# A change to a kernel

A Trainium2 kernel in Tile. Each change is traced through the code before it is run; then its result is given, and at the end why.

## The inputs

From the reference program:

~~~python
D_MODEL = 1024
BATCH = 1
SEQ = 256
DEPTH = 1
GRID_W = 64
CTX_LEN = 256
EPS = 1e-6
ROPE_THETA = 10000.0
Q_BLOCK = 128
DIFF_HEADS = 4
DIFF_HEAD_DIM = 64
DIFF_V_DIM = 2 * DIFF_HEAD_DIM
DIFF_WIDTH = DIFF_HEADS * DIFF_V_DIM
DIFF_SCALE = DIFF_HEAD_DIM ** -0.5
MLA_HEADS = 4
MLA_NOPE = 128
MLA_ROPE = 64
MLA_V = 128
MLA_Q_RANK = 256
MLA_KV_RANK = 128
MLA_WIDTH = MLA_HEADS * MLA_V
MLA_SCALE = (MLA_NOPE + MLA_ROPE) ** -0.5
MIX_WIDTH = DIFF_WIDTH + MLA_WIDTH
ROPE_PAIRS = DIFF_HEAD_DIM // 4
IN_SPLITS = (DIFF_HEADS * 2 * DIFF_HEAD_DIM,
             DIFF_HEADS * 2 * DIFF_HEAD_DIM,
             DIFF_HEADS * DIFF_V_DIM,
             MLA_Q_RANK,
             MLA_KV_RANK,
             MLA_ROPE)
IN_COLS = sum(IN_SPLITS)
N_EXPERTS = 32
TOP_K = 4
D_FF = 1024
SWIGLU_LIMIT = 7.0
SWIGLU_ALPHA = 1.702
MOE_BLOCK = 128
PLE_DIM = 256
MIX_WIDTH_2 = D_MODEL
POOL_WIDTH = MIX_WIDTH_2 // 2
POOL_WINDOWS = (2, 4, 8, 16)
N_POOL_GROUPS = len(POOL_WINDOWS)
def setup_inputs(seed=0):
    out = dict(first_inputs(seed))
    for name, value in second_inputs(seed + 1).items():
        if name != "x":
            out[name + "_2"] = value
    return out
def setup_inputs(seed=0):
    import zlib
    import numpy as np
    out = dict(_drawn_inputs(seed))
    spreads = {}
    factors = {'attn_norm_w': 3.856,
     'q_norm_w': 8.0,
     'kv_norm_w': 8.0,
     'lambda_q1': 4.064,
     'lambda_q2': 64.0,
     'lambda_k2': 3.886,
     'subln_w': 12.773,
     'router_b': 26.702,
     'b1': 28.535,
     'b2': 35.641,
     'attn_sinks_2': 5.295,
     'ln1_b_2': 2.892,
     'ln2_b_2': 3.158,
     'b_ple_gate_2': 8.0,
     'ffn_norm_w': 4.26}
    for name, (base, spread) in spreads.items():
        noise = np.random.default_rng([zlib.crc32(name.encode()), seed]).standard_normal(out[name].shape)
        drawn = base * np.exp(spread * noise) if base else spread * noise
        out[name] = __import__('jax').numpy.asarray(drawn.astype(out[name].dtype))
    for name, factor in factors.items():
        out[name] = (out[name] * factor).astype(out[name].dtype)
    return out
~~~

## The kernel

This version passes the check below. Parts that the changes do not touch are left out, as marked.

~~~python
import math
from collections import deque
from contextlib import ExitStack
import numpy as np
import concourse.bass as bass
import concourse.tile as tile
from concourse import mybir
F32 = mybir.dt.float32
F32R = mybir.dt.float32r
BF16 = mybir.dt.bfloat16
I32 = mybir.dt.int32
U32 = mybir.dt.uint32
AF = mybir.ActivationFunctionType
OP = mybir.AluOpType
AX = mybir.AxisListType
PSUM = bass.MemoryType.PSUM
D = 1024
KT = 8
NE = 32
SLOTS = 64
EB = 2
WB = 7
TAIL = 5
NL = 5
R1, R2, R3, R4 = 5, 0, 4, 6
EPS = 1e-6
LN_EPS = 1e-5
ALPHA = 2.0 ** 0.25
DIFF_SCALE = 64 ** -0.5
MLA_SCALE = 192 ** -0.5
LAM_INIT = 0.8 - 0.6 * math.exp(-0.0)
SLOPES = [2.0 ** (-(h + 1)) for h in range(8)]
LAST = ("win2", "wout2", "ff1", "ff2", "gate")
WIN = ("cq", "dq0", "dq1", "dk0", "dk1", "dv0", "dv1")
# ... lines 35 to 41 stand in the diff
    kc[:, C_ID:C_ID + 128] = np.eye(128)
    kc[:, C_TRI:C_TRI + 128] = (p[:, None] < p[None, :])
    kc[:, C_IOTA:C_IOTA + 128] = (p % SLOTS)[None, :]
    n = 256
    row = np.repeat(np.arange(n // 64, dtype=np.float32), 64)
    col = np.tile(np.arange(64, dtype=np.float32), n // 64)
    inv = np.float32(10000.0) ** (-np.arange(16, dtype=np.float32) / np.float32(16))
    ang = np.stack([row[:, None] * inv, col[:, None] * inv], axis=1).astype(np.float32)
    cos, sin = np.cos(ang), np.sin(ang)
    c64 = np.stack([cos, cos], axis=2).reshape(n, 64)
    s64 = np.stack([-sin, sin], axis=2).reshape(n, 64)
    for t in range(2):
        kc[:, C_COS + 64 * t:C_COS + 64 * t + 64] = c64[128 * t:128 * t + 128]
        kc[:, C_SIN + 64 * t:C_SIN + 64 * t + 64] = s64[128 * t:128 * t + 128]
    dist = p[:, None] + 128 - np.arange(256)[None, :]
# ... lines 57 to 62 stand in the diff
        for t in range(256):
            lo = max(t + 1 - w, 0)
            a[t, lo:t + 1] = 1.0 / (t + 1 - lo)
            a[t, t] -= 1.0
        at = a.T
        pool[:, g, :256] = at[:128]
        pool[:, g, 256:] = at[128:, 128:]
    return kc, pool.reshape(128, 1536)
V = {}
_n = 0
for _k, _w in (("c", 8), ("cc", 8), ("bada", 48), ("anw", 8), ("fnw", 8), ("qnw", 2), ("kvw", 1), ("sub", 1),
               ("psc", 4), ("lam", 4), ("rb", 32), ("sink", 8), ("rw", 256)):
    V[_k] = (_n, _n + _w)
    _n += _w
V_N = _n
SHAPES = {
    "x": (256, D), "ctx": (256, D), "colv": (128, V_N), "kc": (128, C_N), "pool": (128, 1536),
    "ada": (D, 6 * D), "win": (7, 128, 2048), "wkr": (128, 1536), "wuq": (128, 1536), "wukv": (128, 1024),
    "wout": (D, D), "w1": (NE, D, 2 * D), "b1": (NE, 2 * D), "w2": (NE, D, D), "b2": (NE, D),
    "rows": (6, D), "win2": (5, 128, 2048), "wpool": (128, 512), "wout2": (D, D), "ff1": (16, 128, 2048),
    "ff2": (4 * D, D), "wple": (256, D), "pT": (128, 512), "wgate": (4, 128, 2048),
}
class Ring:
    def __init__(self, nc, chunks):
        self.nc, self.chunks = nc, chunks
        self.free, self.live = deque(), deque()
# ... lines 89 to 94 stand in the diff
            self.short.add(pool)
        for _ in range(n):
# ... lines 97 to 111 stand in the diff
                dst = dst.rearrange("p (a b) -> p a b", a=shape[0])
            elif len(shape) == 3:
                dst = dst.rearrange("p (a b c) -> p a b c", a=shape[0], b=shape[1])
            if len(shape) == 3:
                for a in range(shape[0]):
                    self.nc.sync.dma_start(dst[:, a], src[:, a])
            else:
                self.nc.sync.dma_start(dst, src)
            self.live.append((name, dst, (pool, tag)))
            self.nxt += 1
    def has(self, name):
        return any(c[0] == name for c in self.live)
    def take(self, name):
        i = next(i for i, c in enumerate(self.live) if c[0] == name)
        _, t, slot = self.live[i]
        del self.live[i]
        def done():
            self.free.append(slot)
            self.pump()
        return t, done
def w1_view(w, p, c):
    return w[256 * c:256 * c + 256].rearrange("(k p) (g f) -> p k g f", p=128, g=2)[:, :, :, 512 * p:512 * p + 512]
def rows2(w, c):
    return w[256 * c:256 * c + 256].rearrange("(k p) d -> p k d", p=128)
def build(tc, A, out, stop=None):
    nc = tc.nc
    opened = []
    def pool(name, side="left", space=None, bufs=1):
        st = ExitStack()
        kw = dict(name=name, bufs=bufs, reuse_waits="tile")
        if space is not None:
            kw["space"] = space
        else:
            kw["side"] = side
        p = st.enter_context(tc.tile_pool(**kw))
        opened.append(st)
        def close():
            opened.remove(st)
            st.close()
        return p, close
    def finish():
        while opened:
            opened.pop().close()
    pe, act, dve, gps = nc.tensor, nc.scalar, nc.vector, nc.gpsimd
    chunks = []
    def add(name, src, *shape):
        chunks.append((name, src, shape))
    ada = A["ada"]
    later_ada = deque((q, c) for q in (2, 3, 4, 5) for c in range(4))
    for name in EARLY + PROJ:
# ... lines 162 to 164 left out
        elif name == "kr":
            add(name, A["wkr"].rearrange("p (k n) -> p k n", k=KT), KT, 192)
        else:
            add(name, A["win"][WIN.index(name)].rearrange("p (k n) -> p k n", k=KT), KT, 256)
# ... lines 169 to 171 left out
    for c in (2, 3, 0, 1):
        add("wout", rows2(A["wout"], c), 2, D)
# ... lines 174 to 188 left out
    for c in range(5):
        add("win2", A["win2"][c].rearrange("p (k n) -> p k n", k=KT), KT, 256)
    for c in range(4):
        add("wout2", rows2(A["wout2"], c), 2, D)
    for c in range(17):
        if c < 16:
            add("ff1", A["ff1"][c].rearrange("p (k n) -> p k n", k=KT), KT, 256)
        if c:
            add("ff2", rows2(A["ff2"], c - 1), 2, D)
    for c in range(4):
        add("gate", A["wgate"][c].rearrange("p (k n) -> p k n", k=KT), KT, 256)
    ring = Ring(nc, chunks)
# ... lines 201 to 204 left out
    def mm(o, l, r, start=True, stop=True):
        pe.matmul(o, l, r, start=start, stop=stop, skip_group_check=True)
    def parts(hi, lo, src, eng=dve):
        a = act.copy(hi, src)
# ... lines 209 to 211 left out
    kc = cpool.tile([128, C_N], F32, name="kc")
    cv = cpool.tile([128, V_N], F32, name="cv")
    junk = cpool.tile([128, D], BF16, name="junk")
    mod = cpool.tile([128, 4, KT], F32, name="mod")
    mh = cpool.tile([128, 8], F32, name="mh")
    ones = cpool.tile([128, 128], F32, name="ones")
    sel = cpool.tile([128, 32], BF16, name="sel")
    gps.memset(mh, -0.5)
    gps.memset(ones, 1.0)
    warm = cpool.tile([128, 1], F32, name="warm")
    gps.tensor_tensor(warm, ones[:, 0:1], mh[:, 0:1], op=OP.pow)
    def vec(name):
        a, b = V[name]
        return cv[:, a:b]
    ident = kc[:, C_ID:C_ID + 128]
    state = {}
    def rstd_of(pl, ss, n, eps, name):
        w = ss.shape[1]
        v = pl.tile([128, w], F32, name=name + "v", bufs=2)
        dve.tensor_scalar(v, ss, 1.0 / n, eps, op0=OP.mult, op1=OP.add)
        r = pl.tile([128, w], F32, name=name + "r", bufs=2)
        state["pow"] = gps.tensor_tensor(r, v, mh[:, :w], op=OP.pow).ins
        return r
    r1pool, _ = pool("ring1")
    xm, _ = pool("xm")
    hpool, h_close = pool("hT")
    wk, wk_close = pool("work", "right")
    psB, psB_close = pool("psB", space=PSUM)
    psA, psA_close = pool("psA", space=PSUM)
    wl, wl_close = pool("whl")
    xtp, xtp_close = pool("xt", "right")
    xt = {t: xtp.tile([128, D], F32, name="xt", bufs=4) for t in range(4)}
    aw = {}
    def load_ada(j):
        for c in range(2):
            aw[j, c] = xtp.tile([128, 4, 2, 256], F32, name="aw", bufs=4)
            v = ada[512 * c:512 * c + 512, 0:2 * D].rearrange("(k p) (g n) -> p k g n", p=128, g=2)
            for g in range(2):
                nc.sync.dma_start(aw[j, c][:, :, g], v[:, :, g, 256 * j:256 * j + 256])
    nc.sync.dma_start(cv, A["colv"])
    for t in range(2):
        nc.sync.dma_start(xt[2 + t], A["x"][128 * t:128 * t + 128])
    nc.sync.dma_start(kc, A["kc"])
    load_ada(0)
    ring.add(r1pool, 1)
    for t in range(2):
        nc.sync.dma_start(xt[t], A["ctx"][128 * t:128 * t + 128])
    ring.add(r1pool, 1)
    load_ada(1)
    ring.add(r1pool, 1)
# ... lines 262 to 267 stand in the diff
        for h in range(4):
            cols, f = slice(512 * h, 512 * h + 512), w[:, 512 * h:512 * h + 512]
            act.copy(b1p[0:32, cols], f)
            dve.tensor_tensor(f, f, b1p[0:32, cols], op=OP.subtract)
            m = wk.tile([32, 512], BF16, name="b1m")
            act.copy(m, f)
            dve.tensor_tensor(f, f, m, op=OP.subtract)
            act.copy(b1p[32:64, cols], m)
            act.copy(b1p[64:96, cols], f)
        done()
    cs = hpool.tile([128, KT, 32], F32, name="cs")
    gps.memset(cs, 0.0)
    c2 = cv[:, V["c"][0]:V["cc"][1]]
    ce = hpool.tile([128, 16], F32, name="ce")
    act.activation(ce, c2, AF.Exp, scale=-1.0)
    dve.tensor_scalar(ce, ce, 1.0, None, op0=OP.add)
    dve.reciprocal(ce, ce)
    dve.tensor_tensor(cs[:, :, 0:2].rearrange("p k j -> p j k"), ce.rearrange("p (j k) -> p j k", j=2),
                      c2.rearrange("p (j k) -> p j k", j=2), op=OP.mult)
    m0 = hpool.tile([128, 2, KT, 2], F32, name="m0")
    am = hpool.tile([128, KT, 2], F32, name="am")
    def ada_group(j):
        ps = psB.tile([128, 512], F32, name="tp")
        for c in range(2):
            for g in range(4):
                mm(ps[32 * g:32 * g + 32, :], cs[:, 4 * c + g, :], aw[j, c][:, g].rearrange("p a n -> p (a n)"),
                   c == 0, c == 1)
        sb = wk.tile([128, 512], F32, name="pT", bufs=2)
        act.copy(sb, ps)
        o = psA.tile([128, 512], F32, name="tpA")[:, 0:8]
        for b in range(4):
            mm(o[:, 2 * b:2 * b + 2], sb[:, 128 * b:128 * b + 128], kc[:, C_SEL:C_SEL + 2])
        ks = slice(2 * j, 2 * j + 2)
        ba = vec("bada")[:, 0:16].rearrange("p (h k) -> p h k", h=2)[:, :, ks, None].to_broadcast([128, 2, 2, 2])
        dve.tensor_tensor(m0[:, :, ks], o.rearrange("p (h k j) -> p h k j", h=2, k=2), ba, op=OP.add)
        dve.scalar_tensor_tensor(am[:, ks], m0[:, 1, ks], 1.0, vec("anw")[:, ks, None].to_broadcast([128, 2, 2]),
                                 op0=OP.add, op1=OP.mult)
    acc_ada = {}
    later_ada = deque((q, c) for q in (2, 3, 4, 5) for c in range(4))
    def ada_rest():
# ... lines 308 to 329 stand in the diff
        ss = hpool.tile([128, 1], F32, name="ss", bufs=2)
        act.activation(junk, xt[t], AF.Square, accum_out=ss)
        r = rstd_of(hpool, ss, D, EPS, "nx")
        return dve.tensor_scalar(xt[t], xt[t], r, None, op0=OP.mult)
    def tr_x(s):
        norm_x(2 * s)
        last = norm_x(2 * s + 1)
        for k in range(0, KT, 2):
            tp = psB.tile([128, 512], F32, name="sc", bufs=2)
            for j in range(2):
                for t in range(2):
                    tr = pe.transpose(tp[:, 256 * j + 128 * t:256 * j + 128 * t + 128],
                                 xt[2 * s + t][:, 128 * (k + j):128 * (k + j) + 128], ident)
            (act.copy if k % 4 else dve.tensor_copy)(
                xhT[s][:, k:k + 2], tp.rearrange("p (j t) -> p j t", j=2))
        return last.ins, tr.ins
    hTh = hpool.tile([128, KT, 512], F32R, name="hTh")
    hTl = hpool.tile([128, KT, 512], F32R, name="hTl")
    def h_make(s, ks):
        cols = slice(256 * s, 256 * s + 256)
        for k in ks:
            v = xhT[s][:, k]
            dve.tensor_scalar(v, v, am[:, k, 1 - s:2 - s], m0[:, 0, k, 1 - s:2 - s], op0=OP.mult, op1=OP.add)
            act.copy(hTh[:, k, cols], v)
        for k in ks:
            dve.tensor_tensor(hTl[:, k, cols], xhT[s][:, k], hTh[:, k, cols], op=OP.subtract)
    def split_to(pl, src, bufs=3, eng=dve):
        n = src.shape[-1] * (src.shape[1] if len(src.shape) == 3 else 1)
        h = pl.tile([128, 1024], F32R, name="wh", bufs=bufs)[:, :n]
        l = pl.tile([128, 1024], F32R, name="wlo", bufs=bufs)[:, :n]
        if len(src.shape) == 3:
            h = h.rearrange("p (k n) -> p k n", k=src.shape[1])
            l = l.rearrange("p (k n) -> p k n", k=src.shape[1])
        parts(h, l, src, eng)
        return h, l
    def do_rope(dst, src, n):
        tmp = ptp.tile([128, 2, 256], F32, name="rtmp", bufs=1)[:, :, :n]
        def table(c, t):
            return kc[:, c + 64 * t:c + 64 * t + 64][:, None, :].to_broadcast([128, n // 64, 64])
        for t in range(2):
            dve.tensor_tensor(tmp[:, t].rearrange("p (n h k) -> p (n h) k", h=4, k=16).rearrange("p (m h) k -> p m h k", h=2),
                              src[:, t].rearrange("p (m h k) -> p m h k", h=2, k=16)[:, :, ::-1, :],
                              table(C_SIN, t).rearrange("p n (h k) -> p n h k", k=16), op=OP.mult)
            dve.tensor_tensor(dst[:, t].rearrange("p (n k) -> p n k", k=64), src[:, t].rearrange("p (n k) -> p n k", k=64),
                              table(C_COS, t), op=OP.mult)
# ... lines 375 to 378 left out
    def proj(name, banks=None):
# ... lines 380 to 382 left out
        def split(half):
            if half == 0:
                res["w"] = ring.take(name)
# ... lines 386 to 390 left out
        def mms(ks, w):
            if 0 in ks:
                res["o"] = [(banks or (lambda: psA.tile([128, 2, 256], F32, name="pj", bufs=2)))()
                            for _ in range(len(tts) // 2)]
            for b in range(len(tts) // 2):
                for k in ks:
                    for i in range(2):
                        t = tts[2 * b + i]
                        mm3(res["o"][b][:, i, :n], (hTh[:, k, 128 * t:128 * t + 128], hTl[:, k, 128 * t:128 * t + 128]),
                            (w[0][:, k % 4], w[1][:, k % 4]), k == 0 and i == 0, k == KT - 1)
        def post():
            o = res["o"]
            if name == "cq":
# ... lines 404 to 410 left out
                def later():
                    tp = psA.tile([128, 2, 256], F32, name="tpA")
# ... lines 413 to 418 left out
                    h, l = [wk.tile([128, 2, 256], F32R, name=n, bufs=EB) for n in ("e0", "e1")]
                    parts(h, l, f)
                    state["cq"] = h, l
                deferred.append(later)
            elif name == "kr":
# ... lines 424 to 432 left out
                act.copy(kr[:, 0:2, 0], o[0][:, :, 128:192])
                do_rope(kr[:, 2:4, 0], o[1][:, :, 128:192], 64)
                dve.tensor_copy(kr[:, :, 1], kr[:, :, 0])
                def later():
                    tp = psA.tile([128, 512], F32, name="tpA")
# ... lines 438 to 441 left out
                    h, l = [wk.tile([128, 512], F32R, name=n, bufs=EB) for n in ("e0", "e1")]
                    parts(h, l, f)
                    state["ck"] = h, l
                    tp = psB.tile([128, 512], F32, name="tp")
# ... lines 446 to 448 left out
                    act.copy(state["krT"], tp)
                deferred.append(later)
            elif name[:2] == "dq":
# ... lines 452 to 454 left out
                def later():
                    tp = psA.tile([128, 2, 256], F32, name="tpA")
# ... lines 457 to 461 left out
                    for c in range(2):
                        r, o = slice(64 * c, 64 * c + 64), slice(64 - 64 * c, 128 - 64 * c)
                        act.copy(hi[r, :, c], tp[r])
                        dve.tensor_tensor(lo[r], tp[r], hi[r, :, c], op=OP.subtract)
                        act.copy(hi[o, :, c], tp[r])
                    K["q", i] = hi, lo
                    ready.add(name)
                deferred.append(later)
            elif name[:2] == "dk":
                i = int(name[2])
                kb = [ptp.tile([128, 2, 256], F32, name=n, bufs=1) for n in ("pa", "pc")]
                act.copy(kb[0], o[0])
                do_rope(kb[1], o[1], 256)
                def later():
                    K["k", i] = kk = qk.tile([128, 2, 2, 512], F32R, name="K", bufs=2)
                    for h in range(2):
                        tp = psA.tile([128, 512], F32, name="tpA")
# ... lines 479 to 481 left out
                        for c in range(2):
                            r, o = slice(64 * c, 64 * c + 64), slice(64 - 64 * c, 128 - 64 * c)
                            act.copy(kk[r, h, c], tp[r])
                            dve.tensor_tensor(kk[o, h, c], tp[r], kk[r, h, c], op=OP.subtract)
                    ready.add(name)
                deferred.append(later)
            else:
                i = int(name[2])
                for b in range(2):
                    (act.copy if b else dve.tensor_copy)(vD[:, 2 * b:2 * b + 2, 256 * i:256 * i + 256], o[b])
# ... lines 492 to 497 left out
    def unit_uq():
        def mm_nope(w):
            o = [psA.tile([128, 2, 256], F32, name="pj", bufs=2) for _ in range(2)]
# ... lines 501 to 506 left out
        def post_nope():
            for b in range(2):
                (act.copy if b else dve.tensor_copy)(qnT[:, 2 * b:2 * b + 2, :], state["uqo"][b])
        def mm_rope(w):
            o = psB.tile([128, 2, 256], F32, name="sc", bufs=2)
# ... lines 512 to 517 left out
        def post_rope():
            q = ptp.tile([128, 2, 256], F32, name="pd", bufs=1)
            do_rope(q, state["uqr"], 256)
            def later():
                tp = psA.tile([128, 2, 256], F32, name="tpA")
# ... lines 523 to 525 left out
                act.copy(qrT, tp)
            deferred.append(later)
        def split_nope():
            state["uq"] = ring.take("uq")
# ... lines 530 to 535 left out
    def unit_ukv():
        def split():
            w, done = ring.take("ukv")
# ... lines 539 to 541 left out
        def mms(w):
            h, l = state["ck"]
            for i in range(8):
                p = (psA if i % 2 else psB).tile([128, 512], F32, name="pj" if i % 2 else "sc", bufs=2)
# ... lines 546 to 553 left out
                (act.copy if i % 2 else dve.tensor_copy)(dst, p)
            ready.add("ukv")
        return [(split, mms, None)]
    lam = wk.tile([128, 4], F32, name="lam")
    lv = vec("lam")
    dve.tensor_tensor(lam[:, 0:2], lv[:, 0:4:2], lv[:, 1:4:2], op=OP.mult)
    lp = psB.tile([128, 512], F32, name="tp")
    mm(lp[:, 0:2], ones, lam[:, 0:2])
    act.activation(lam[:, 2:4], lp[:, 0:2], AF.Exp)
    nlam = wk.tile([128, 1], F32, name="nlam")
    dve.tensor_tensor(nlam, lam[:, 3:4], lam[:, 2:3], op=OP.subtract)
    dve.tensor_scalar(nlam, nlam, -LAM_INIT, None, op0=OP.add)
    subs = wk.tile([128, 1], F32, name="subs")
# ... lines 567 to 576 left out
    def scores(s):
        kind, i, t = steps[s]
        ts = slice(128 * t, 128 * t + 128)
        b = [psB.tile([128, 512], F32, name="sc", bufs=2) for _ in range(2)]
        for c in range(2):
            if kind == "m":
                mm(b[c], qnT[:, 2 * i + c, ts], knT[:, 2 * i + c, :], True, False)
        for c in range(2):
            half = slice(64 * c, 64 * c + 64)
            if kind == "m":
                mm(b[c], qrT[half, i, ts], krT[half, :], False, True)
            else:
                (qs, ql), ks = K["q", i // 2], K["k", i // 2]
                mm(b[c], qs[:, i % 2, c, ts], ks[:, i % 2, c], True, False)
                mm(b[c], ql[half, i % 2, ts], ks[half, i % 2, c], False, True)
        S[s] = dict(b=b)
    def soft(s):
        kind, i, t = steps[s]
        b = S[s]["b"]
        scale = MLA_SCALE if kind == "m" else DIFF_SCALE
        nb = wk.tile([128, 2], F32, name="nb", bufs=2)
        ss = wk.tile([128, 2], F32, name="ssd", bufs=3)
        es = []
        for c in range(2):
            dve.tensor_reduce(nb[:, c:c + 1], b[c], axis=AX.X, op=OP.max)
            dve.tensor_scalar(nb[:, c:c + 1], nb[:, c:c + 1], -scale, None, op0=OP.mult)
            e = wk.tile([128, 512], F32, name=f"e{c}", bufs=EB)
            act.activation(e, b[c], AF.Exp, bias=nb[:, c:c + 1], scale=scale, accum_out=ss[:, c:c + 1])
            es.append(e)
        dve.reciprocal(ss, ss)
        if kind == "d":
            dve.tensor_tensor(ss[:, 1:2], ss[:, 1:2], nlam, op=OP.mult)
            act.activation(es[1], es[1], AF.Identity, scale=ss[:, 1:2])
# ... lines 610 to 612 left out
    def trans(s):
        S[s]["pT"] = []
        for c, e in enumerate(S[s]["es"]):
            tp = psB.tile([128, 512], F32, name="tp")
            for k in range(4):
                pe.transpose(tp[:, 128 * k:128 * k + 128], e[:, 128 * k:128 * k + 128], ident)
            pT = wk.tile([128, 512], F32, name="pT", bufs=2)
            (dve.tensor_copy if c else act.copy)(pT, tp)
            S[s]["pT"].append(pT)
    def attend(s):
        kind, i, t = steps[s]
        g = (kind, i if kind == "m" else i // 2)
        if g not in groups:
            groups[g] = dict(o=psB.tile([128, 4, 128], F32, name="o"), n=0)
        G = groups[g]
        v = vM if kind == "m" else vD
        for c, pT in enumerate(S[s]["pT"]):
            h = 2 * i + c if kind == "m" else i
            o = G["o"][:, 2 * t + h % 2, :]
            for k in range(4):
                mm(o, pT[:, 128 * k:128 * k + 128], v[:, k, 128 * h:128 * h + 128], k == 0, k == 3)
# ... lines 634 to 639 left out
        G["mix"] = mix = wk.tile([128, 4, 128], F32, name="mix", bufs=2)
# ... lines 641 to 645 left out
        sq = wk.tile([128, 4], F32, name="sqd", bufs=2)
        for i in range(4):
            act.activation(junk[:, :128], o[:, i], AF.Square, accum_out=sq[:, i:i + 1])
        r = rstd_of(wk, sq, 128, EPS, "od")
# ... lines 650 to 652 left out
    def mix_t(g):
        while len(mixT) < 2:
            mixT.append(xm.tile([128, KT, 256], F32R, name="xm", bufs=2))
        tp = psB.tile([128, 512], F32, name="tp")
# ... lines 657 to 659 left out
        if g[0] == "d":
            src = wk.tile([128, 512], F32, name="pT", bufs=2)
# ... lines 662 to 665 left out
    side = dict(next=0)
    def side_steps():
        while side["next"] < len(steps) and step_ready(side["next"]):
            n = side["next"]
# ... lines 670 to 673 left out
            side["next"] += 1
    def run_units(us):
        splits = {0: us[0][0]()}
        for i, (_, m, post) in enumerate(us):
# ... lines 678 to 686 left out
            while i >= 4 and ring.has("ada"):
                ada_rest()
    E = {"cq": proj("cq", lambda: psB.tile([128, 2, 256], F32, name="o")), "kr": proj("kr"),
         "dk0": proj("dk0", lambda: psB.tile([128, 2, 256], F32, name="sc", bufs=2))}
    W = {}
    last = tr_x(1)
    with tc.issue_after(last[0]), tc.issue_after(last[1]):
# ... lines 694 to 724 left out
    dve.tensor_copy(sel, kc[:, C_SEL:C_SEL + 32])
# ... lines 726 to 728 left out
    krT = state["krT"]
    vM = qk.tile([128, 4, 512], F32, name="vM")
    vD = qk.tile([128, 4, 512], F32, name="vD")
    units = []
    for name in PROJ:
        units += unit_uq() + unit_ukv() if name == "u" else unit_proj(name)
    run_units(units)
    ptp_close()
    wl_close()
    h_close()
    psA_close()
    psC, psC_close = pool("psC", space=PSUM)
    r2pool, _ = pool("ring2")
    ring.add(r2pool, R2)
    r3pool, r3_close = pool("ring3")
    ring.add(r3pool, R3, True)
    mxp, mx_close = pool("wout", "right")
    gaB = mxp.tile([128, D], F32, name="gaB")
    seq = [(c, j) for c in (2, 3, 0, 1) for j in range(2)]
    acc = [[psC.tile([128, 512], F32, name="acc", bufs=4) for _ in range(2)] for _ in range(2)]
    def out_units(name, mixT, acc, pl):
        live = {}
        def split(c, j):
            if j == 0:
                live[c] = ring.take(name)
            r = split_to(pl, live[c][0][:, j])
            if j == 1:
                live[c][1]()
            return r
        def mms(i, c, j, w, ts=(0, 1)):
            k = 2 * c + j
            for t in ts:
                for b in range(2):
                    mm3(acc[t][b], [m[:, k, 128 * t:128 * t + 128] for m in mixT],
                        [v[:, 512 * b:512 * b + 512] for v in w], i == 0, i == 7)
        return [(lambda c=c, j=j: split(c, j), lambda w, ts=(0, 1), i=i, c=c, j=j: mms(i, c, j, w, ts))
                for i, (c, j) in enumerate(seq)]
    us = out_units("wout", mixT, acc, mxp)
    ws = {}
    for i, (_, m) in enumerate(us):
        for j in range(i, min(i + 3, len(us))):
            if j not in ws:
                ws[j] = us[j][0]()
        if i < 6:
# ... lines 773 to 780 stand in the diff
            for b in range(2):
                tp = psB.tile([128, 512], F32, name="tp")
                for j in range(4):
                    mm(tp[:, 128 * j:128 * j + 128], mod[:, 0, 4 * b + j:4 * b + j + 1].to_broadcast([128, 128]), ident)
                act.copy(gaB[:, 512 * b:512 * b + 512], tp)
    for t in range(2):
        for i in (6, 7):
            us[i][1](ws[i], (t,))
    for t in range(2):
        for b in range(2):
            cols = slice(512 * b, 512 * b + 512)
            y = wk.tile([128, 512], F32, name=f"e{b}", bufs=EB)
            dve.tensor_tensor(y, acc[t][b], gaB[:, cols], op=OP.mult)
            dve.tensor_tensor(x[:, t, cols], x[:, t, cols], y, op=OP.add)
    mx_close()
    qk_close()
    wk_close()
    psC_close()
    psB_close()
    if stop == "x1":
        for t in range(2):
            nc.sync.dma_start(out[128 * t:128 * t + 128], x[:, t])
        return finish()
    plp, _ = pool("ple", "right")
    ple = plp.tile([128, 2, D], F32, name="ple")
    rowA = plp.tile([128, D], F32, name="rowA")
    nc.scalar.dma_start(rowA, A["rows"][0:1].to_broadcast([128, D]))
    mo, mo_close = pool("moe", "right")
    r4pool, r4_close = pool("ring4")
    ring.add(r4pool, R4, True)
    mw, mw_close = pool("moework", "right")
    rp, rp_close = pool("route", "right")
    psM, psM_close = pool("psM", space=PSUM)
    xh2 = xm.tile([128, 2, D], F32, name="xm", bufs=2)
    a2 = mo.tile([128, KT], F32, name="a2")
    sf = mod[:, 1]
    gf = mod[:, 3]
    dve.scalar_tensor_tensor(a2, mod[:, 2], 1.0, vec("fnw"), op0=OP.add, op1=OP.mult)
    gfB = mo.tile([128, 512], F32, name="gfB")
    gp = psM.tile([128, 512], F32, name="hid", bufs=2)
    for h in range(2):
        for b in range(4):
            mm(gp[64 * h:64 * h + 64, 128 * b:128 * b + 128],
               gf[:, 4 * h + b:4 * h + b + 1].to_broadcast([128, 64]), ident)
    act.copy(gfB, gp)
    trib = rp.tile([128, 128], BF16, name="trib")
    onesb = rp.tile([128, 128], BF16, name="onesb")
    gps.tensor_copy(trib, kc[:, C_TRI:C_TRI + 128])
# ... lines 829 to 834 left out
    def modulated(dst, src, k, eng):
        if eng == 0:
            dve.tensor_scalar(dst, src, a2[:, k:k + 1], sf[:, k:k + 1], op0=OP.mult, op1=OP.add)
        else:
            act.activation(dst, src, AF.Identity, bias=sf[:, k:k + 1], scale=a2[:, k:k + 1])
    hfT = xm.tile([128, KT, 256], F32, name="xm", bufs=2)
    for t in range(2):
        for k4 in range(2):
            tp = psM.tile([128, 4, 128], F32, name="tp", bufs=3)
# ... lines 844 to 849 left out
    rw = vec("rw").rearrange("p (k e) -> p k e", k=KT)
    for t in range(2):
        for k in range(KT):
            mm(lgp[:, t], hfT[:, k, 128 * t:128 * t + 128], rw[:, k], k == 0, k == KT - 1)
# ... lines 854 to 869 left out
    io32 = kc[:, C_IO32:C_IO32 + 32]
# ... lines 871 to 880 left out
    mm(rkp[:, 0], trib, mask[:, 0])
    mm(rkp[:, 1], onesb, mask[:, 0], True, False)
    mm(rkp[:, 1], trib, mask[:, 1], False, True)
# ... lines 884 to 886 left out
    iota2 = kc[:, C_IOTA:C_IOTA + 128].rearrange("p (e s) -> p e s", e=2)
# ... lines 888 to 893 left out
    def gather(oh, xg):
        n = xg.shape[2]
        for k4 in range(2):
            g = psM.tile([128, 4, 128], F32, name="tp", bufs=3)
            for k in range(4):
                for t in range(2):
                    mm(g[:, k, :n], xh2[:, t, 128 * (4 * k4 + k):128 * (4 * k4 + k) + 128], oh[:, t], t == 0, t == 1)
# ... lines 901 to 903 left out
    def gather_pair(q):
        xg[q] = mo.tile([128, KT, 128], F32, name="xg", bufs=2)
# ... lines 906 to 908 left out
    pT = rp.tile([128, 2, 256], F32, name="pT")
    nc.scalar.dma_start(pT, A["pT"].rearrange("p (k t) -> p k t", k=2))
    w, done = ring.take("ple")
    for t in range(2):
        for h in range(2):
            o = psM.tile([128, 512], F32, name="cb", bufs=2)
            for k in range(2):
                mm(o, pT[:, k, 128 * t:128 * t + 128], w[:, k, 512 * h:512 * h + 512], k == 0, k == 1)
            act.copy(ple[:, t, 512 * h:512 * h + 512], o)
# ... lines 918 to 921 left out
    mm(rkp[:, 2], onesb, mask[:, 0], True, False)
    mm(rkp[:, 2], onesb, mask[:, 1], False, True)
# ... lines 924 to 928 left out
    def gemm1(xgs, w, p, selector):
        hid = psM.tile([128, 512], F32, name="hid", bufs=2)
        for k in range(KT):
            wk, done = w(k)
            for h in range(2):
                mm(hid[64 * h:64 * h + 64].rearrange("p (g f) -> p g f", g=2), xgs[:, k, :],
                   wk[:, :, 256 * h:256 * h + 256], k == 0, False)
            done()
        b1v = b1p.rearrange("q (g f) -> q g f", g=2)
        for h in range(2):
            c0 = 512 * p + 256 * h
            mm(hid[64 * h:64 * h + 64].rearrange("p (g f) -> p g f", g=2), selector,
               b1v[:, :, c0:c0 + 256], False, True)
        return hid
    def swiglu(hid):
# ... lines 944 to 947 left out
        act.activation(s, g, AF.Sigmoid, scale=1.702)
# ... lines 949 to 952 left out
    def gemm2(a, w, y, p):
        tp = psM.tile([128, 2, 128], F32, name="tp", bufs=3)
# ... lines 955 to 957 left out
        act.copy(aT, tp)
        for k in range(4):
            wk, done = w(k)
            for d in range(2):
                mm(y[64 * d:64 * d + 64], aT[:, k % 2, 64 * (k // 2):64 * (k // 2) + 64], wk[:, 512 * d:512 * d + 512],
                   p == 0 and k == 0, p == 1 and k == 3)
            done()
    def gated_t(rank, gate, base):
        tp = psM.tile([128, 256], F32, name="tp", bufs=3)
        og = mw.tile([128, 2, 128], F32, name="og", bufs=2)
        for t in range(2):
            src = kc[:, C_IOTA:C_IOTA + 128]
# ... lines 970 to 976 left out
        act.copy(gT, tp)
# ... lines 978 to 982 left out
    def combine2(ys, gT):
        for t in range(2):
            cb = [psM.tile([128, 512], F32, name="cb", bufs=2) for _ in range(2)]
            for d in range(2):
                mm(cb[d], gT[64 * d:64 * d + 64, 128 * t:128 * t + 128], ys[64 * d:64 * d + 64])
            for d in range(2):
                cols = slice(512 * d, 512 * d + 512)
                dve.tensor_tensor(x[:, t, cols], x[:, t, cols], cb[d], op=OP.add)
    def overflow():
        most = nc.values_load(cnt[0:1, 32:33], min_val=0, max_val=256)
        ovw, ovg = [mo.tile([128, KT, 128], F32, name="xg", bufs=2) for _ in range(2)]
        ovw = ovw.rearrange("p k n -> p (k n)")
        with tc.If(most > SLOTS):
            ov, ov_close = pool("over", "right")
            with tc.For_i(0, NE) as e:
# ... lines 998 to 1000 left out
                with tc.If(have > SLOTS):
# ... lines 1002 to 1021 left out
                    for j in range(1, 4):
                        io = ov.tile([128, SLOTS], F32, name="io")
                        dve.tensor_scalar(io, kc[:, C_IOTA:C_IOTA + SLOTS], float(SLOTS * j), None, op0=OP.add)
# ... lines 1025 to 1036 left out
    def b2_term():
# ... lines 1038 to 1048 left out
        act.copy(gdT, gp[:, :256])
        for h in range(2):
            rows = slice(64 * h, 64 * h + 32)
            dve.tensor_tensor(b2x[rows], b2x[rows], gfB[rows], op=OP.mult)
        for t in range(2):
            for h in range(2):
                rows, cols = slice(64 * h, 64 * h + 32), slice(512 * h, 512 * h + 512)
                gp = psM.tile([128, 512], F32, name="cb", bufs=2)
                mm(gp, gdT[rows, 128 * t:128 * t + 128], b2x[rows])
                dve.tensor_tensor(x[:, t, cols], x[:, t, cols], gp, op=OP.add)
    def ring_w(name):
        cur = {}
        def get(k):
            if k % 2 == 0:
                cur["w"] = ring.take(name)
# ... lines 1064 to 1093 left out
    def halves(name):
        live = {}
        def split(half, eng):
            if half == 0:
                live[0] = ring.take(name)
# ... lines 1099 to 1105 left out
    class Stream:
        def __init__(self, splits):
            self.splits, self.out = splits, deque()
        def ahead(self, n=WB, eng=dve):
            while self.splits and len(self.out) < n:
                self.out.append(self.splits.popleft()(eng))
        def next(self, more=True):
            if more:
                self.ahead()
            return self.out.popleft()
# ... lines 1116 to 1120 left out
    for name in order:
        s = halves(name)
        for h in range(2):
            sp.append(lambda eng, s=s, h=h: s(h, eng))
    ws = Stream(sp)
    def first_splits():
        r4_close()
        r3_close()
        w5.append(pool("whl5")[0])
        ws.ahead(2, gps)
        cb = [[psM.tile([128, 512], F32, name=n, bufs=2) for _ in range(2)] for n in ("hid", "cb")]
        for t in range(2):
            for d in range(2):
                mm(cb[t][d], ident, x[:, t, 512 * d:512 * d + 512], True, False)
        return lambda ys, gT: last_combine(cb, ys, gT)
    def to_t(t, bank):
        if not xT:
            xT.extend(xm.tile([128, KT, 256], F32R, name="xm", bufs=2) for _ in range(2))
# ... lines 1139 to 1145 left out
    def last_combine(cb, ys, gT):
        for t in range(2):
            for d in range(2):
                mm(cb[t][d], gT[64 * d:64 * d + 64, 128 * t:128 * t + 128], ys[64 * d:64 * d + 64], False, True)
        for t in range(2):
            for h in range(2):
                cols = slice(512 * h, 512 * h + 512)
                dve.tensor_tensor(x[:, t, cols], cb[t][h], rowA[:, cols], op=OP.mult)
            norm3_end[:] = to_t(t, lambda k: psM.tile([128, 4, 128], F32, name="tp", bufs=3))
        for t in range(2):
            ss = plp.tile([128, 2], F32, name="ss3", bufs=2)
            for h in range(2):
                act.activation(junk[:, :512], cb[t][h], AF.Square, scale=1 / 32, accum_out=ss[:, h:h + 1])
# ... lines 1159 to 1163 left out
            norm3.append((r[:, 1:2], dg))
# ... lines 1165 to 1184 left out
    def weights_still(o):
        for half in range(2):
            w = ws.next()
            for c in range(2):
                for k in range(4):
                    kk = 4 * half + k
                    mm3(o[:, c], (w[0][:, k, 128 * c:128 * c + 128], w[1][:, k, 128 * c:128 * c + 128]),
                        (xT[0][:, kk], xT[1][:, kk]), kk == 0 and c == 0, kk == KT - 1)
        return o
    def tokens_still(o):
        for half in range(2):
            w = ws.next()
            for t in range(2):
                for k in range(4):
                    kk = 4 * half + k
                    mm3(o[:, t], (xT[0][:, kk, 128 * t:128 * t + 128], xT[1][:, kk, 128 * t:128 * t + 128]),
                        (w[0][:, k], w[1][:, k]), kk == 0 and t == 0, kk == KT - 1)
        return o
    def tokens_half(o, ws, t):
        for kk in range(KT):
            w = ws[kk // 4]
            mm3(o[:, t], (xT[0][:, kk, 128 * t:128 * t + 128], xT[1][:, kk, 128 * t:128 * t + 128]),
                (w[0][:, kk % 4], w[1][:, kk % 4]), kk == 0 and t == 0, kk == KT - 1)
    def bank_t(k4):
        return psZ.tile([128, 4, 128], F32, name=("tp", "o")[k4])
    first = bank(), [ws.next(False) for _ in range(2)]
# ... lines 1211 to 1218 left out
    mixT2 = [bt.tile([128, KT, 256], F32R, name=n) for n in ("mix2h", "mix2l")]
# ... lines 1220 to 1222 left out
    for t in range(2):
        act.activation(kS[:, t], kv[:, t, 0:128], AF.Identity, scale=norm3[t][0])
        act.activation(vS[:, t], kv[:, t, 128:256], AF.Identity, scale=norm3[t][0])
    tp = psZ.tile([128, 2, 128], F32, name="tp")
    for t in range(2):
        pe.transpose(tp[:, t], kS[:, t], ident)
    for h in range(2):
        src = tp[64 * h:64 * h + 64].rearrange("p t n -> p (t n)")
        dve.tensor_copy(kT2[0:64, h], src)
        act.copy(kT2[64:128, h], src)
    rB = bt.tile([128, 256], F32, name="rB")
    tp = psZ.tile([128, 256], F32, name="o")
    for t in range(2):
        mm(tp[:, 128 * t:128 * t + 128], ones, norm3[t][1])
    act.activation(rB, tp, AF.Identity, scale=0.125)
# ... lines 1238 to 1240 left out
    alibi = kc[:, C_ALIBI:C_ALIBI + 256]
    sink = vec("sink")
    sk = {}
    def swa_scores(b):
# ... lines 1245 to 1247 left out
        for h in range(8):
            half = slice(64 * (h % 2), 64 * (h % 2) + 64)
            p = psZ.tile([128, 256], F32, name="sc", bufs=2)[:, :n]
            mm(p, q2T[half, h // 2, 128 * b:128 * b + 128], kT2[half, h // 4, 256 - n if b == 1 else 0:n])
# ... lines 1252 to 1265 left out
    def swa_out(b):
# ... lines 1267 to 1269 left out
        for h2 in range(4):
            tp = psZ.tile([128, 2, 2, 128], F32, name="tp")
# ... lines 1272 to 1275 left out
            (act.copy if h2 % 2 else dve.tensor_copy)(eT[:, :, :nt], tp[:, :, :nt])
            for i in range(2):
                h = 2 * h2 + i
                for j in range(nt):
                    kt = j if b else 0
                    mm(o[:, h], eT[:, i, j], vS[:, kt, 64 * (h // 4):64 * (h // 4) + 64], j == 0, j == nt - 1)
# ... lines 1282 to 1284 left out
        tp = psZ.tile([128, 4, 128], F32, name="tp")
# ... lines 1286 to 1288 left out
    def put_mix(src, k0, t0, nt):
        hi = mixT2[0][:, k0:k0 + src.shape[1], t0:t0 + nt]
        act.copy(hi, src)
# ... lines 1292 to 1297 left out
    for i in range(2):
        z = tokens_still(bank())
        for t in range(2):
            act.activation(uS[:, t, 256 * i:256 * i + 256], z[:, t], AF.Identity, scale=norm3[t][0])
    dS = bt.tile([128, 4, 256], F32, name="q2T")
    for i in range(2):
        d = bank()
        for j in range(2):
            g = 2 * i + j
            mm(d[:, j], uS[:, 0, 128 * g:128 * g + 128], poolA[:, g, 0:256], True, False)
            mm(d[:, j, 128:256], uS[:, 1, 128 * g:128 * g + 128], poolA[:, g, 256:384], False, True)
        (act.copy if i else dve.tensor_copy)(dS[:, 2 * i:2 * i + 2], d)
    yp = bt.tile([128, 4, 256], F32, name="uS")
    for i in range(2):
        d = bank()
        for j in range(2):
            g = 2 * i + j
            mm(d[:, j], wpool[:, g], dS[:, g])
# ... lines 1316 to 1322 left out
    def layer_norm(t, acc, g, b):
        st = bk.tile([128, 2, 6], F32, name="st", bufs=2)
        hs = [slice(512 * h, 512 * h + 512) for h in range(2)]
        for h, cols in enumerate(hs):
# ... lines 1327 to 1336 left out
    for k in range(KT - NL):
        w = ws.next()
# ... lines 1339 to 1341 left out
    last = [ws.next(False) for _ in range(NL)]
    ws.ahead(4)
    for t in range(2):
        for b in range(2):
            for i, w in enumerate(last):
                to_acc(acc, mixT2, KT - NL + i, w, t, b, False, i == NL - 1)
# ... lines 1348 to 1357 left out
    def ff1(c):
        o = psZ.tile([128, 2, 256], F32, name="sc", bufs=2)
# ... lines 1360 to 1369 left out
    def ff2(c):
        a = ffT.pop(c)
        for j in range(2):
            w = ws.next()
# ... lines 1374 to 1376 left out
    first = [(psZ.tile([128, 2, 256], F32, name="sc", bufs=2), [ws.next(False), ws.next(False)]) for _ in range(2)]
# ... lines 1378 to 1384 left out
    for c, (o, _) in enumerate(first):
        r = bf.tile([128, 2, 256], F32, name="relu", bufs=2)
        act.activation(r, o, AF.Relu)
        tp = psZ.tile([128, 2, 256], F32, name=("tp", "o")[c])
# ... lines 1389 to 1401 left out
    last = [(ffT[c], j, ws.next(False)) for c in (14, 15) for j in range(2)]
    ws.ahead(4)
    for t in range(2):
        for b in range(2):
            for i, (a, j, w) in enumerate(last):
# ... lines 1407 to 1414 left out
    def gate(o, c, ts):
        cols = slice(256 * c, 256 * c + 256)
# ... lines 1417 to 1424 left out
    for c2 in range(2):
        first = [(bank(), [ws.next(False), ws.next(False)]) for _ in range(2)]
        for t in range(2):
# ... lines 1428 to 1431 left out
            if c2 == 1:
                for c, (o, _) in enumerate(first):
                    gate(o, 2 + c, slice(t, t + 1))
        if c2 == 0:
            with tc.issue_after(end[0]), tc.issue_after(end[1]):
                ws.ahead()
            for c, (o, _) in enumerate(first):
                gate(o, c, slice(0, 2))
    finish()
def lay_out(i):
    def cols(v):
        return np.asarray(v, np.float32).reshape(-1, 128).T
    kc, pool = shape_constants()
    cv = np.zeros((128, V_N), np.float32)
# ... lines 1446 to 1457 left out
    put("lam", np.stack([i[f"lambda_{n}"][0] for n in ("q1", "k1", "q2", "k2")], axis=1))
    put("rb", np.broadcast_to(i["router_b"], (128, 32)))
    put("sink", np.broadcast_to(i["attn_sinks_2"], (128, 8)))
# ... lines 1461 to 1464 left out
    at = {"dq0": 0, "dq1": 256, "dk0": 512, "dk1": 768, "dv0": 1024, "dv1": 1280, "cq": 1536}
    win = np.stack([ktiles(w[:, at[n]:at[n] + 256]) for n in WIN])
    uq = i["w_uq"][0].reshape(256, 4, 192)
    wuq = np.concatenate([ktiles(uq[:, :, :128].reshape(256, 512)), ktiles(uq[:, :, 128:].reshape(256, 256))], axis=1)
    ukv = i["w_ukv"][0].reshape(128, 4, 256)
    wukv = np.concatenate([ukv[:, :, :128].reshape(128, 512), ukv[:, :, 128:].reshape(128, 512)], axis=1)
    w2 = i["w_in_2"][0]
    win2 = np.stack([ktiles(w2[:, c:c + 256]) for c in (1024, 512, 768, 0, 256)])
    return {
        "x": i["x"][0], "ctx": i["ctx"][0], "colv": cv, "kc": kc, "pool": pool, "ada": i["w_ada"][0],
        "win": win, "wkr": ktiles(w[:, 1792:]), "wuq": wuq, "wukv": wukv, "wout": i["w_out"][0],
        "w1": i["w1"][0], "b1": i["b1"][0], "w2": i["w2"][0], "b2": i["b2"][0],
        "rows": np.stack([i["final_norm_w"], i["ln1_g_2"][0], i["ln1_b_2"][0], i["ln2_g_2"][0], i["ln2_b_2"][0],
                          i["b_ple_gate_2"][0]]),
        "win2": win2, "wpool": i["w_pool_2"][0].transpose(1, 0, 2).reshape(128, 512), "wout2": i["w_out_2"][0],
        "ff1": np.stack([ktiles(i["w_ff1_2"][0][:, 256 * c:256 * c + 256]) for c in range(16)]),
        "ff2": i["w_ff2_2"][0], "wple": i["w_ple_2"][0], "pT": ktiles(i["p_2"][0, 0].T),
        "wgate": np.stack([ktiles(i["w_ple_gate_2"][0][:, 256 * c:256 * c + 256]) for c in range(4)]),
    }
def kernel(**inputs):
    import concourse.bacc as bacc
    from concourse.bass_utils import run_bass_kernel_spmd
    laid = lay_out({k: np.asarray(v) for k, v in inputs.items()})
    nc = bacc.Bacc("TRN2", target_bir_lowering=False, num_devices=1)
    arrays, aps = {}, {}
    for name, a in laid.items():
        assert a.shape == SHAPES[name], (name, a.shape)
        arrays[f"in_{name}_dram"] = np.ascontiguousarray(a)
# ... lines 1493 to 1498 left out
~~~

## The check

Each version is built for the chip and then run in the instruction-level simulator with its race detector on. The run must end, and the outputs must be finite and agree with the reference within bounds. A version can fail by a data race, a semaphore race, a deadlock, NaN or inf, wrong values, a read of memory that it has not written, or a refusal by the build. The simulator fills memory that was never written with NaN and refuses most reads of bytes that still belong to an earlier tile. Tile gives a tile its slot at its first write; tiles of one tag take their slots in the order in which the code first writes them, while other ready work may be reordered; a deadlock over slots is found when the kernel is built.

## Change 1, to the kernel above

~~~diff
--- before.py
+++ after.py
@@ -35,7 +35,7 @@
 EARLY = ("cq", "kr", "dk0")
 PROJ = ("dv0", "u", "dq0", "dk1", "dq1", "dv1")
 REST = {"u": 4, "dq0": 4, "dk1": 4, "dq1": 4}
-C_ID, C_TRI, C_IOTA, C_COS, C_SIN, C_ALIBI, C_IO32, C_SEL, C_N = 0, 128, 256, 384, 512, 640, 896, 928, 960
+C_ID, C_TRI, C_IOTA, C_COS, C_SIN, C_ALIBI, C_IO32, C_SEL, C_HALF, C_N = 0, 128, 256, 384, 512, 640, 896, 928, 960, 962
 def shape_constants():
     kc = np.zeros((128, C_N), np.float32)
     p = np.arange(128)
@@ -57,6 +57,7 @@
     kc[:, C_ALIBI:C_ALIBI + 256] = np.where((dist >= 0) & (dist < 128), -dist, -1e30)
     kc[:, C_IO32:C_IO32 + 32] = np.arange(32)[None, :]
     kc[:, C_SEL:C_SEL + 32] = (p[:, None] % 32 == np.arange(32)[None, :])
+    kc[:, C_HALF:C_HALF + 2] = (p[:, None] % 32 == 0) & (p[:, None] // 64 == np.arange(2)[None, :])
     pool = np.zeros((128, 4, 384), np.float32)
     for g, w in enumerate((2, 4, 8, 16)):
         a = np.zeros((256, 256), np.float64)
@@ -89,6 +90,7 @@
         self.nxt = 0
         self.made = 0
         self.short = set()
+        self.lent = next(i for i, c in enumerate(chunks) if c[0] == "wout") + 2
         self.last = next(i for i, c in enumerate(chunks) if c[0] in LAST) - TAIL
     def add(self, pool, n, short=False):
         if short:
@@ -97,15 +99,22 @@
             self.free.append((pool, f"w{self.made}"))
             self.made += 1
         self.pump()
+    def lend(self, t):
+        self.free.append((None, t))
+        self.pump()
+    def limit(self, pool):
+        if pool is None:
+            return self.lent
+        return self.last if pool in self.short else len(self.chunks)
     def pump(self):
         while self.free and self.nxt < len(self.chunks):
             name, src, shape = self.chunks[self.nxt]
-            slot = next((s for s in self.free if self.nxt < self.last or s[0] not in self.short), None)
+            slot = next((s for s in self.free if self.nxt < self.limit(s[0])), None)
             if slot is None:
                 return
             self.free.remove(slot)
             pool, tag = slot
-            t = pool.tile([128, 2048], F32, name=tag)
+            t = tag if pool is None else pool.tile([128, 2048], F32, name=tag)
             n = int(np.prod(shape))
             dst = t[:src.shape[0], :n] if len(shape) == 1 else t[:, :n]
             if len(shape) == 2:
@@ -262,6 +271,7 @@
     load_ada(2)
     load_ada(3)
     ring.add(r1pool, R1 - 3)
+    ring.lend(x.rearrange("p t d -> p (t d)"))
     b1p = cpool.tile([96, 2 * D], BF16, name="b1p")
     def b1_parts():
         w, done = ring.take("b1")
@@ -308,22 +318,20 @@
         w, done = ring.take("ada")
         q, c = later_ada.popleft()
         if c == 0:
-            if q >= 4:
-                ada_sum(q - 2)
-            acc_ada[q] = x[:, q % 2]
-        a = acc_ada[q]
+            acc_ada[q] = psA.tile([128, 512], F32, name="ad")
         for j in range(2):
-            sc = cs[:, 2 * c + j, 0:1]
-            if c == 0 and j == 0:
-                act.activation(a, w[:, j], AF.Identity, scale=sc)
-            else:
-                dve.scalar_tensor_tensor(a, w[:, j], sc, a, op0=OP.mult, op1=OP.add)
+            for h in range(2):
+                g = 2 * h + j
+                mm(acc_ada[q][32 * g:32 * g + 32, :], cs[:, 2 * c + j, :], w[:, j, 512 * h:512 * h + 512], c == 0, c == 3)
         done()
+        if c == 3:
+            ada_sum(q)
     def ada_sum(q):
-        a = acc_ada.pop(q)
-        o = psB.tile([128, 512], F32, name="tp")[:, 0:KT]
+        sb = wk.tile([128, 512], F32, name="pT", bufs=2)
+        act.copy(sb, acc_ada.pop(q))
+        o = psA.tile([128, 512], F32, name="tpA")[:, 0:KT]
         for b in range(KT):
-            mm(o[:, b:b + 1], a[:, 128 * b:128 * b + 128], ones[:, 0:1])
+            mm(o[:, b:b + 1], sb[:, 128 * (b % 4):128 * (b % 4) + 128], kc[:, C_HALF + b // 4:C_HALF + b // 4 + 1])
         dve.tensor_tensor(mod[:, q - 2], o, vec("bada")[:, KT * q:KT * q + KT], op=OP.add)
     xhT = [xm.tile([128, KT, 256], F32, name="xm", bufs=2) for _ in range(2)]
     def norm_x(t):
@@ -773,8 +781,6 @@
             m(ws[i])
         if i == 5:
             b1_parts()
-            for q in (4, 5):
-                ada_sum(q)
             for t in range(2):
                 nc.sync.dma_start(x[:, t], A["x"][128 * t:128 * t + 128])
         if i == 0:
~~~

### Trace

1. The diff, hunk by hunk.
- Hunk 1: adds `C_HALF` = 960; `C_N` goes from 960 to 962, so `kc` is [128, 962].
- Hunk 2: column 960 is 1 at partitions 0 and 32, column 961 at partitions 64 and 96.
- Hunk 3: `self.lent` = index of the first "wout" chunk + 2.
- Hunk 4: `lend` and `limit`; a slot `(None, t)` reuses tile `t` and makes no new tile.
- Hunk 5: `x`, viewed as [128, 2048], is lent after the R1 = 5 slots.
- Hunk 6: `ada_rest` accumulates by matmul into a new psA tag "ad"; `ada_sum` runs at c == 3 and uses tags "pT" and "tpA".
- Hunk 7: removes `ada_sum(4)` and `ada_sum(5)` from the wout loop at i == 5.

2. Constants. `SHAPES["kc"]` and the `kc` tile both use `C_N`. `nc.sync.dma_start(kc, A["kc"])` writes all 962 columns, 960 and 961 included, before `ada_sum` reads them. Growth is 8 bytes per partition.

3. Do the PSUM banks suffice? psB and psA are open together. psB tags: "tp" 1, "sc" 2, "o" 1, so 4 banks. psA tags: "tpA" 1, "pj" 2, and now "ad" 1 ([128, 512] fp32, 2 KiB), so 4 banks. The printed total is 8. The Trainium skill, PSUM — Partial Sum Buffer, gives 8 banks of 2 KiB per partition. Later psC takes 4 banks after `psA_close()`, again 8 with psB. The printed tags fit exactly; tags in omitted lines cannot be counted.

4. The new accumulation. For q = 2:
- c = 0: j=0,h=0 gives g=0 (k-tile 0, columns 0..511); j=0,h=1 gives g=2; j=1,h=0 gives g=1; j=1,h=1 gives g=3. All have start True.
- c = 1 and 2 use k-tiles 2,3 and 4,5, neither flag. c = 3 uses 6,7 with stop.

Do four starts in one bank clear each other? Each output is `[32 * g:32 * g + 32]`, M = 32, one quadrant. The same PSUM page states that a first matmul clears the written bits only on the quadrants it writes and that groups in different quadrants of a bank are independent. All four matmuls read partitions 0..127, one row tile, so its row-tile warning does not apply. Other matmuls between the calls go to other tags and banks. All 128 × 512 elements are written at c = 0, so `act.copy(sb, ...)` reads nothing unwritten.

5. Operands. `cs[:, 2 * c + j, :]` is [128, 32] fp32, fully written by `gps.memset(cs, 0.0)` and the later multiply into columns 0:2. `w[:, j, 512 * h:512 * h + 512]` is [128, 512] fp32 in SBUF; the old code used `w[:, j]` against the 1024-wide `x[:, q % 2]`, so the chunk is (2, D). N = 512 fills one bank. Row 0 of each quadrant holds the `c` result, row 1 the `cc` result, the rest zero.

6. The sum. Quadrants 0 and 1 (partitions 0, 32) hold h = 0 for even and odd k-tiles; quadrants 2 and 3 (64, 96) hold h = 1. For b = 0: `sb[:, 0:128]` against column 960 adds rows 0 and 32, features 0..127. For b = 5: `sb[:, 128:256]` against column 961 gives features 640..767. For b = 7: features 896..1023. This equals the old `a[:, 128 * b:128 * b + 128]` order, and it picks column 0 of `cs` as the old `0:1` did. The eight one-column matmuls each start and stop alone, so cleared bits do no harm. The final add has one PSUM input.

7. Do all 16 chunks get consumed before psA closes? The only printed caller is `while i >= 4 and ring.has("ada")` in `run_units`. That caller is inside `run_units`, and `hpool`, which holds `cs`, closes right after it, so all 16 calls likely fall inside it. One more ring slot makes chunks live earlier, never later. `ada_sum(5)` therefore runs at q = 5, c = 3, before `psA_close()`, and `mod[:, 0..3]` is written before `gaB` and `a2` read it. The removed block took a "tp" use and reads of `x` with it; nothing else depended on those.

8. Slot cycles on "ad", "tpA" and "pT". "ad" for q + 1 is first written after `act.copy` of q, which is traced earlier. The "tpA" tile in `ada_sum` is written and read inside the function; each printed `later()` does likewise with its own. "pT" has 2 slots: `trans` makes one or two tiles that `attend` reads. If `ada_sum` were traced between a two-tile `trans` and its `attend`, its copy would wait for `attend`. Its TensorE matmuls would then need to follow `attend`, and other ready work may be reordered, so the copy merely waits. `attend` needs neither "tpA" nor "ad". The order in `side_steps` (lines 670 to 673) is left out; the printed lines give no cycle.

9. The lent tile. `x` is [128, 2, 1024] fp32, 8 KiB, the size of a ring tile. The line that creates it is left out (cpool region, 201 to 211). It takes chunk 5 at `lend`, the sixth chunk. Each refill is a DMA into the same tile, traced inside `done()` after the readers of the earlier chunk, so Tile's tracking on that tile gives the write-after-read wait. Every view `dst` is read only over the extent that its DMA wrote. The old writers of `x` before the reload, the `acc_ada` sums, are gone.

10. Can the reload of `x` overwrite a live chunk? The limit is `self.nxt < self.lent`, so `x` can hold at most the second wout chunk. Wout chunks come in the order c = 2, 3, 0, 1, matching `seq`. In the wout loop the lookahead is `range(i, min(i + 3, 8))`:
- i = 0 splits units 0,1,2: the first chunk is done at unit 1.
- i = 1 splits unit 3: the second chunk is done.
- i = 5 reloads `x`.

Any chunk in `x` up to that index is finished by i = 1. When it is done, `nxt` is already at or past `lent` or the chunk given is still within the limit. The "b1" chunk is taken at i = 5; its place in the list is left out, but `b1_parts()` is traced before the reload, so even in `x` its reads come first. After `lent` the slot stays in `free` and `limit(None)` rejects it for good.

11. Ring supply afterwards. Past `lent` only the original slots are eligible, under the old rule: `self.last` for short pools, else `len(self.chunks)`. `take` finds its chunk live no later than before. `next(...)` skips the dead slot.

12. Precision. The modulation is now an fp32 matmul summed in PSUM, instead of VectorE fp32 sums, and is still followed by fp32 matmuls; the summation order changes.

13. Weighing. No printed line yields a fault. The riskiest new access is the reload `nc.sync.dma_start(x[:, t], A["x"][...])` over ring data, closed by `self.lent = ... + 2` with the second wout chunk done at i = 1. Next is the eighth PSUM bank, which fits on the printed count; a hidden psA or psB tag would make the build refuse. A "pT" slot cycle is possible but not shown. The forecast is a pass.

Verdict before the run: it passes the check (chance of passing: 77 in 100).

### Result

The version passed the check.

## Why change 1 passed

A near version failed with a data race:

~~~text
PsumBankConflict: PSUM bank conflict (core 0): PE WRITE(tpA_1174) and the earlier PE WRITE(tpA_1174) both use PSUM bank 4, partitions 0-31, and nothing orders them: the earlier instruction is PE instruction #637 and engine PE is only synchronized with PE instructions through #629. PSUM collision: two Tensor Engine matmuls from different row tiles (stationary operands at SBUF partitions 0 and 64, tiling mode 64x128) write the same PSUM bank quadrant (partitions 0-127 and 0-127) without ordering. The PE array runs different row tiles of one tiling mode concurrently; on trn2 this is NRT error 1004 (PSUM_COLLISION) at 4 or more fp32 columns per matmul and silently wrong sums at 1-2 columns.
[cut]
~~~

From that version to this one (the hunks that bear on the fault; 3 others are left out):

~~~diff
--- before.py
+++ after.py
@@ -36,5 +36,5 @@
 PROJ = ("dv0", "u", "dq0", "dk1", "dq1", "dv1")
 REST = {"u": 4, "dq0": 4, "dk1": 4, "dq1": 4}
-C_ID, C_TRI, C_IOTA, C_COS, C_SIN, C_ALIBI, C_IO32, C_SEL, C_N = 0, 128, 256, 384, 512, 640, 896, 928, 960
+C_ID, C_TRI, C_IOTA, C_COS, C_SIN, C_ALIBI, C_IO32, C_SEL, C_HALF, C_N = 0, 128, 256, 384, 512, 640, 896, 928, 960, 962
 def shape_constants():
     kc = np.zeros((128, C_N), np.float32)
@@ -58,4 +58,5 @@
     kc[:, C_IO32:C_IO32 + 32] = np.arange(32)[None, :]
     kc[:, C_SEL:C_SEL + 32] = (p[:, None] % 32 == np.arange(32)[None, :])
+    kc[:, C_HALF:C_HALF + 2] = (p[:, None] % 32 == 0) & (p[:, None] // 64 == np.arange(2)[None, :])
     pool = np.zeros((128, 4, 384), np.float32)
     for g, w in enumerate((2, 4, 8, 16)):
@@ -322,6 +332,5 @@
         o = psA.tile([128, 512], F32, name="tpA")[:, 0:KT]
         for b in range(KT):
-            r = slice(64 * (b // 4), 64 * (b // 4) + 64)
-            mm(o[:, b:b + 1], sb[r, 128 * (b % 4):128 * (b % 4) + 128], kc[r, C_SEL:C_SEL + 1])
+            mm(o[:, b:b + 1], sb[:, 128 * (b % 4):128 * (b % 4) + 128], kc[:, C_HALF + b // 4:C_HALF + b // 4 + 1])
         dve.tensor_tensor(mod[:, q - 2], o, vec("bada")[:, KT * q:KT * q + KT], op=OP.add)
     xhT = [xm.tile([128, KT, 256], F32, name="xm", bufs=2) for _ in range(2)]
~~~

The fragile place is the final sum in `ada_sum`, where eight one-column matmuls write one "tpA" bank. The near version used `r = slice(64 * (b // 4), 64 * (b // 4) + 64)` with `sb[r, ...]` and `kc[r, C_SEL:C_SEL + 1]`. For b = 0..3 the stationary operand started at partition 0, and for b = 4..7 at partition 64. These are the message's "stationary operands at SBUF partitions 0 and 64, tiling mode 64x128", both writing tpA_1174 in bank 4; the message numbers only the earlier write (#637) and does not say which values of b the two matmuls have.

The rule stands in the message and in the Trainium skill, PSUM — Partial Sum Buffer: different row tiles of one tiling mode must not write one bank × quadrant at once unless software orders them. Both give silently wrong sums at 1-2 columns, the width here (not run on a chip).

This version reads `sb[:, 128 * (b % 4):128 * (b % 4) + 128]` over all 128 partitions, so all eight matmuls share one row tile. The half is chosen by data instead: `kc[:, C_HALF + b // 4:C_HALF + b // 4 + 1]` holds 1 at partitions 0 and 32 in column 960, and at 64 and 96 in column 961.

The trace in hindsight. Steps 4 and 6 decided it, but the row-tile test was applied only to the "ad" matmuls. For the eight "tpA" matmuls, step 6 checked indices and written bits, not the row tile, and step 13 ranked the reload of `x` riskiest; the near version failed in "tpA". Steps 3, 5 (chunk shape), 7, 8, 9 and 10 ("b1" position) rested on left-out lines. The pass settles that the banks fit, that no "pT" slot cycle exists, and that the simulator found no race on the lent `x`.

To carry over. When a change adds several matmuls that write one PSUM tile, check the start partition and the tiling mode of each stationary operand: slices at 0 and 64 in one tiling mode (here 64x128) are different row tiles and must not write the same bank × quadrant without ordering. A full-partition operand with a 0/1 selector column keeps them in one row tile.
